# A change to a kernel

A Trainium2 kernel in raw Bass. Each change is traced through the code before it is run; then its result is given, and at the end why.

## The inputs

From the reference program:

~~~python
D_MODEL = 2048
BATCH = 1
SEQ = 256
DEPTH = 1
DEC_BATCH = 8
DEC_SEQ = 8
PAST_LEN = 1024
PAGE_SIZE = 128
N_HEADS = 16
HEAD_DIM = 64
KV_HEADS = 4
NSA_WIDTH = N_HEADS * HEAD_DIM
KV_WIDTH = KV_HEADS * HEAD_DIM
ROT_DIM = HEAD_DIM // 4
ROPE_THETA = 500000.0
L_CMP = 32
STRIDE = 16
CMP_R = L_CMP // STRIDE
CMP_HIDDEN = 128
L_SEL = 64
SEL_RATIO = L_SEL // STRIDE
SEL_INNER = (L_SEL - L_CMP) // STRIDE + 1
TOP_N = 16
WINDOW = 512
WIN_QB = 128
SEL_QB = 32
SGU_WIDTH = D_MODEL // 2
SGU_GROUPS = 8
SGU_GROUP_DIM = SGU_WIDTH // SGU_GROUPS
CHUNK = 128
MIX_WIDTH = NSA_WIDTH + SGU_WIDTH
IN_COLS = NSA_WIDTH + 6 * KV_WIDTH + 3 * N_HEADS + 2 * SGU_WIDTH
N_MEM = 256
MEM_HEADS = 4
MEM_HEAD_DIM = 128
MEM_WIDTH = MEM_HEADS * MEM_HEAD_DIM
N_GROUPS = 4
EXPERTS_PER_GROUP = 4
N_EXPERTS = N_GROUPS * EXPERTS_PER_GROUP
TOP_K_IN_GROUP = 2
EXPERT_FF = 512
EPS = 1e-6
NEG_INF = -1e30
BIG = 1e9
kernel_name = 'nsa_gmlp_hybrid_step'
~~~

The reference program's inputs, by name, type and shape:

~~~text
x_prompt: float32 [1, 256, 2048]
x_sample: float32 [8, 8, 2048]
cache_cmp_k: float32 [1, 80, 128, 4, 64]
cache_cmp_v: float32 [1, 80, 128, 4, 64]
cache_sel_k: float32 [1, 80, 128, 4, 64]
cache_sel_v: float32 [1, 80, 128, 4, 64]
cache_win_k: float32 [1, 8, 512, 4, 64]
cache_win_v: float32 [1, 8, 512, 4, 64]
cache_mem_k: float32 [1, 8, 256, 4, 128]
cache_mem_v: float32 [1, 8, 256, 4, 128]
page_table: int32 [8, 8]
mem_prompt: float32 [1, 256, 2048]
w_in: float32 [1, 2048, 4656]
g_attn_norm: float32 [1, 2048]
pe_cmp_k: float32 [1, 32, 64]
w_cmp_k1: float32 [1, 2048, 128]
w_cmp_k2: float32 [1, 128, 64]
pe_cmp_v: float32 [1, 32, 64]
w_cmp_v1: float32 [1, 2048, 128]
w_cmp_v2: float32 [1, 128, 64]
g_sgu_v: float32 [1, 1024]
w_sgu: float32 [1, 8, 128, 128]
b_sgu: float32 [1, 8, 128]
g_nsa_out: float32 [1, 1024]
g_sgu_out: float32 [1, 1024]
w_out: float32 [1, 2048, 2048]
g_mem_norm: float32 [1, 2048]
g_mem_src: float32 [1, 2048]
w_mem_q: float32 [1, 2048, 512]
w_mem_k: float32 [1, 2048, 512]
w_mem_v: float32 [1, 2048, 512]
w_mem_o: float32 [1, 512, 2048]
g_moe_norm: float32 [1, 2048]
w_router_group: float32 [1, 2048, 4]
w_router_expert: float32 [1, 2048, 16]
w_exp_gate: float32 [1, 16, 2048, 512]
w_exp_up: float32 [1, 16, 2048, 512]
w_exp_down: float32 [1, 16, 512, 2048]
g_final: float32 [2048]
~~~

## The kernel

This version passes the check below. Parts that the changes do not touch are left out, as marked.

~~~python
from contextlib import ExitStack, contextmanager
import concourse.bass as bass
import numpy as np
from concourse import mybir
F32 = mybir.dt.float32
I32 = mybir.dt.int32
ALU = mybir.AluOpType
ACT = mybir.ActivationFunctionType
AX = mybir.AxisListType.X
D = 2048
P = 128
KC = D // P
# ... lines 13 to 15 left out
NS = NB * NT
# ... lines 17 to 41 left out
NE = 16
# ... lines 43 to 48 left out
TILES = 3
def shape_constants():
    p = np.arange(P)
    rows = np.zeros((TILES, P))
    rows[0], rows[1] = p, P + p
    rows[2] = PAST + p % NT
# ... lines 55 to 91 left out
class Steps:
    def __init__(self, sem):
        self.sem, self.n, self.turn, self.eng = sem, 0, 0, None
    def on(self, eng):
        self.eng = eng
        return self
    def link(self, ins):
        self.n += 1
        ins.then_inc(self.sem, 1)
        self.eng.wait_ge(self.sem, self.turn + self.n)
    @contextmanager
    def loop(self, i, turns, per):
        start, self.turn = self.n, i * per
        yield
        assert self.n - start == per, self.n - start
        self.n, self.turn = start + turns * per, 0
def trunk(nc, A, out, scratch, const_at):
    top = ExitStack()
    with top:
        def sb(scope, name, shape, dt=F32):
            return scope.enter_context(nc.sbuf_tensor(name, shape, dt))
        kept_sems, phase_sems = [], []
        def sem(name, keep=False):
            handle = nc.alloc_semaphore(name=name)
            (kept_sems if keep else phase_sems).append(handle)
            return handle
# ... lines 118 to 151 left out
        def norm_transpose(tag, tiles, segs, stores=(), ahead=(), last=()):
# ... lines 153 to 156 left out
            with ExitStack() as scope:
# ... lines 158 to 175 left out
                def _(dve):
                    own = dve_steps.on(dve)
                    dve.wait_ge(squared, n * ns)
                    dve.tensor_scalar(ms[:, :], ms[:, :], 1.0 / width, EPS, ALU.mult, ALU.add).then_inc(scaled, 1)
# ... lines 180 to 190 left out
                    def drain(i):
                        for j in range(4):
                            dve.wait_ge(turned, 4 * i + j + 1)
                            dve.tensor_tensor(tiles[i][2][:, 4 * j:4 * j + 4, :],
                                              bank[(i % 2) * 4 + j].rearrange("p (c r) -> p c r", c=4),
                                              tiles[i][1][:, 4 * j:4 * j + 4].unsqueeze(2).to_broadcast([P, 4, P]),
                                              ALU.mult).then_inc(drained, 1)
                    for i in range(n + 1):
                        if i < n:
                            normalise(i)
                        if i >= 1:
                            drain(i - 1)
# ... lines 203 to 213 left out
                if stores or ahead or last:
                    @block.sync
                    def _(sp):
                        for dst, src, loaded in ahead:
                            sp.dma_start(dst, src).then_inc(loaded, 16)
                        for i, (dst, rows) in enumerate(stores):
                            sp.wait_ge(normed, ns * (i + 1))
                            sp.dma_start(dst, hn[0:rows, i % 2, :]).then_inc(stored[i % 2], 16)
# ... lines 222 to 226 left out
        def transpose_jobs(tag, jobs, loads=(), after=None):
# ... lines 228 to 230 left out
            with nc.Block() as block:
# ... lines 232 to 236 left out
                def _(pe):
                    if loads:
                        pe.wait_ge(loaded, 16 * len(loads))
# ... lines 240 to 248 left out
                def copies(eng, copy, v):
                    for n, (_, pairs) in enumerate(jobs):
                        if n % 2 != v:
                            continue
                        eng.wait_ge(turned[v], n // 2 + 1)
# ... lines 254 to 262 left out
        def project(tag, hT, toks, plan, wbuf, residual=False, chunks=KC, aside=None, first=None, x_loaded=None):
# ... lines 264 to 266 left out
            pairs, tile_of, peeled = plan
# ... lines 268 to 274 left out
            with nc.Block() as block:
                @block.sync
                def _(sp):
                    def load(u, i, w, width, dst):
                        sp.wait_ge(ready[u], i * toks)
                        sp.dma_start(wbuf[u][:, 0:chunks, 0:width], w).then_inc(loaded[u], 16)
# ... lines 281 to 316 left out
                def _(dve):
                    if x_loaded:
                        dve.wait_ge(*x_loaded)
                    def take(u, i, w, width, dst):
                        for r in range(0, toks) if residual else range(1, toks, 2):
                            dve.wait_ge(ready[u], i * toks + r + 1)
                            if residual:
                                dve.tensor_tensor(dst(r), bank[4 * u + r][:, 0:width], dst(r), ALU.add).then_inc(copied[u], 1)
# ... lines 325 to 379 left out
        with ExitStack() as scope:
# ... lines 381 to 383 left out
            with ExitStack() as inner:
# ... lines 385 to 410 left out
                def _(dve):
# ... lines 412 to 433 left out
                    dve.tensor_scalar(vms[:, :], vms[:, :], 1.0 / SW, EPS, ALU.mult, ALU.add).then_inc(v_scaled, 1)
# ... lines 435 to 479 left out
            for r in range(TILES):
                rows = slice(r * P, (r + 1) * P)
# ... lines 482 to 498 left out
        with ExitStack() as scope:
# ... lines 500 to 519 left out
            def turns(eng, body, own=None, per=0):
                with eng.Fori(0, NB // 2 - 1) as i:
                    with own.loop(i, NB // 2 - 1, per) if own else ExitStack():
                        for u in range(2):
                            body(i * 2 + u, u, i, 9)
                for turn in range(NB - 2, TURNS):
                    body(turn, turn % 2, turn // 2, TURNS - 1 - turn)
            with nc.Block() as block:
                @block.sync
                def _(sp):
# ... lines 530 to 538 left out
                    def load(turn, u, i, left):
                        name = ("cache_cmp_k", "cache_cmp_v")[u]
                        if u == 0 and not is_prompt(turn):
                            ids.clear()
                            for j in range(2 * NPG):
                                ids.append(sp.value_load(pages[0:1, bass.ds(i * 2 * NPG + j, 1)], min_val=0, max_val=A[name].shape[1] - 1))
                        for v in range(2):
                            sp.wait_ge(regrouped[v], turn)
                        rows = raw[:, :, :].rearrange("p v n -> p (v n)")
                        if is_prompt(turn):
                            src = out[("cmp_k_p", "cmp_v_p")[u]][0, 0].rearrange("(n s) g d -> n (s g d)", s=STRIDE)
                            for n in range(NSUBP):
                                sp.dma_start(rows[n:n + 1, :], src[n:n + 1, :]).then_inc(raw_loaded, 16)
                            return
                        for j in range(2 * NPG):
                            src = A[name][0, bass.ds(ids[j], 1)].rearrange("o (n s) g d -> (o n) (s g d)", s=STRIDE)
                            sp.dma_start(rows[8 * j:8 * j + 8, :], src).then_inc(raw_loaded, 16)
                    turns(sp, load)
                @block.tensor
                def _(pe):
# ... lines 559 to 581 left out
                    def step(turn, u, i, left):
                        if left > 0:
                            turn_blocks(turn + 1)
                        prompt = is_prompt(turn)
                        n = NSUBP if prompt else P
                        nk = NCP if prompt else NCS
                        groups = NG if prompt else 2 * NG
                        for v in range(2):
                            pe.wait_ge(sub_copied[v], turn * 4 + 4)
                        for q in range(8):
                            x = subT[:, u, q, 0:4 * n].rearrange("p (k n) -> p k n", k=groups)
                            for r in range(2):
                                mm = pe.matmul(bank[4][:, 0:groups * nk], w1[:, u, 8 * r + q, :], x[:, :, r:r + nk],
                                               start=(q == 0 and r == 0), stop=(q == 7 and r == 1))
                        mm.then_inc(hid_summed, 1)
                        pe.wait_ge(hid_ready, turn + 1)
                        pe.wait_ge(kv_kept, turn)
                        if u == 0:
                            mm = pe.matmul(bank[5][:, 0:groups * nk], w2k[:, :], hid[:, 0:groups * nk], start=True, stop=True)
                        else:
                            for k in range(groups):
                                mm = pe.matmul(bank[6][0:nk, HD * k:HD * k + HD], hid[:, nk * k:nk * k + nk], w2v[:, :],
                                               start=True, stop=True)
                        mm.then_inc(kv_made, 1)
                    turn_blocks(0)
                    turns(pe, step)
                def regroup(eng, copy, v, turn):
                    n = NSUBP if is_prompt(turn) else P
                    eng.wait_ge(raw_loaded, turn * 256 + 256)
                    eng.wait_ge(sub_turned[1][v], turn * 2)
                    copy(rawg[0:n, v, :].rearrange("p (g s d) -> p g s d", g=NG, d=HD),
                         raw[0:n, v, :].rearrange("p (s g d) -> p g s d", g=NG, d=HD)).then_inc(regrouped[v], 1)
                def copy_blocks(eng, copy, v, turn, u):
                    wide = 4 * (NSUBP if is_prompt(turn) else P)
                    for k in range(4):
                        q = 2 * k + v
                        eng.wait_ge(sub_turned[v][k // 2], turn * 2 + k % 2 + 1)
                        copy(subT[:, u, q, 0:wide], bank[q % 4][:, 0:wide]).then_inc(sub_copied[v], 1)
                @block.scalar
                def _(act):
                    def step(turn, u, i, left):
                        if left > 0:
                            copy_blocks(act, act.copy, 0, turn + 1, 1 - u)
                        if left > 1:
                            regroup(act, act.copy, 0, turn + 2)
                        cols = NG * NCP if is_prompt(turn) else 2 * NG * NCS
                        act.wait_ge(hid_summed, turn + 1)
                        act.wait_ge(kv_made, turn)
                        act.activation(hid[:, 0:cols], bank[4][:, 0:cols], ACT.Silu, bias=pe_bias[:, u:u + 1]).then_inc(hid_ready, 1)
# ... lines 631 to 636 left out
                def _(dve):
# ... lines 638 to 641 left out
                    def step(turn, u, i, left):
                        if left > 0:
                            copy_blocks(dve, dve.tensor_copy, 1, turn + 1, 1 - u)
                        if left > 1:
                            regroup(dve, dve.tensor_copy, 1, turn + 2)
                        prompt = is_prompt(turn)
                        dve.wait_ge(kv_made, turn + 1)
                        if u == 0:
                            n = NCP if prompt else 2 * NCS
                            for h in range(2):
                                rows = slice(64 * h, 64 * h + 64)
                                src = bank[5][rows, 0:NG * n].rearrange("p (c g n) -> p c g n", c=2, g=2)[:, :, h, :]
                                dst = kcT_p[rows, :, :] if prompt else kcT[rows, :, bass.ds(i * n, n)]
                                ins = dve.tensor_copy(dst, src)
                        elif prompt:
                            ins = dve.tensor_copy(vc_p[:, :], bank[6][0:NCP, 0:KVW])
                        else:
                            ins = dve.tensor_copy(vc[:, bass.ds(i * 2, 2), :].rearrange("p b (g d) -> p g b d", g=NG),
                                                  bank[6][0:NCS, :].rearrange("p (g b d) -> p g b d", g=NG, b=2))
                        ins.then_inc(kv_kept, 1)
# ... lines 662 to 671 left out
        with ExitStack() as scope:
# ... lines 673 to 680 left out
            with nc.Block() as block:
# ... lines 682 to 687 left out
                def _(dve):
# ... lines 689 to 691 left out
                    for src, dst in ((qT, q_bd), (qrT, qr_bd)):
                        for c in range(2):
                            for h in range(2):
                                rows = slice(64 * h, 64 * h + 64)
                                a = (2 * c + h) * 32
                                dve.tensor_copy(dst[rows, c, :, a:a + 32].rearrange("p b (j t) -> p j b t", j=NJ),
                                                src[rows, 4 * c:4 * c + 4, 256:256 + NS].rearrange("p j (b t) -> p j b t", b=NB)).then_inc(bd_ready, 1)
# ... lines 699 to 742 left out
        with ExitStack() as scope:
# ... lines 744 to 767 left out
            with nc.Block() as block:
                @block.sync
                def _(sp):
                    def load(b, u, i, left):
                        ids = [sp.value_load(pages[0:1, bass.ds(b * NPG + j, 1)], min_val=0, max_val=A["cache_sel_k"].shape[1] - 1)
                               for j in range(NPG)]
                        for kind in "kv":
                            if kind == "k":
                                sp.wait_ge(k_turned[1], b * 3)
                                to, done = k_in[:, :, :], k_loaded
                            else:
                                sp.wait_ge(o_made[u], i)
                                to, done = v_in[:, u, :, :], v_loaded[u]
                            for j in range(NPG):
                                sp.dma_start(to[:, j, :], A["cache_sel_" + kind][0, bass.ds(ids[j], 1)].rearrange("o p g d -> (o p) (g d)")).then_inc(done, 16)
                            sp.dma_start(to[:, NPG:12, :], A["cache_win_" + kind][0, bass.ds(b, 1)].rearrange("o (n p) g d -> p (o n) (g d)", p=P)).then_inc(done, 16)
# ... lines 784 to 789 left out
                def _(pe):
# ... lines 791 to 816 left out
                    def step(b, u, i, left):
# ... lines 818 to 847 left out
                def copy_keys(eng, copy, v, b):
                    for n, (c, m) in enumerate(KBLOCKS):
                        if n % 2 == v:
                            eng.wait_ge(k_turned[v], b * 3 + n // 2 + 1)
# ... lines 852 to 854 left out
                def _(act):
# ... lines 856 to 860 left out
                    def values(b):
                        act.copy(vc_now[:, :], vc[:, bass.ds(b, 1), :].rearrange("p o n -> p (o n)")).then_inc(vc_ready, 1)
# ... lines 863 to 866 left out
                    def step(b, u, i, left):
                        for n, blocks in enumerate(PBLOCKS):
                            act.wait_ge(p_turned, b * 4 + n + 1)
                            full = [k for k, x in enumerate(blocks) if x[2] == P]
                            part = [k for k, x in enumerate(blocks) if x[2] < P]
                            for k in part:
                                act.copy(pT[0:NS, blocks[k][0], :], bank[6 + n % 2][0:NS, k * P:k * P + P])
                            a, z, slot = full[0], full[-1] + 1, blocks[full[0]][0]
                            act.copy(pT[:, slot:slot + z - a, :], bank[6 + n % 2][:, a * P:z * P].rearrange("p (k r) -> p k r", r=P)).then_inc(p_copied, 1)
                        if left:
                            exps(b + 1, 1 - u)
                            act.wait_ge(o_made[u], i + 1)
                            values(b + 1)
                        if left > 1:
                            copy_keys(act, act.copy, 0, b + 2)
                    samples(act, step)
                @block.vector
                def _(dve):
                    own = dve_steps.on(dve)
                    one = lambda v: v.rearrange("p o n -> p (o n)")
                    def queries(b):
                        dve.tensor_copy(q_now[:, :, :], qr_bd[:, :, bass.ds(b, 1), :].rearrange("p c o r -> p c (o r)")).then_inc(q_ready, 1)
                    def take(b, u):
                        dve.wait_ge(key_scored, b + 1)
                        drop = one(drop_add[:, bass.ds(b, 1), :])
                        new = one(cst("new_add", to="p (b n) -> p b n", b=NB)[:, bass.ds(b, 1), :])
                        for a, width, src, mask in (
# ... lines 894 to 900 left out
                            ins = dve.scalar_tensor_tensor(out=dst, in0=src, scalar=SCALE, in1=mask, op0=ALU.mult, op1=ALU.add)
# ... lines 902 to 906 left out
                    def normalise(b, u):
                        dve.wait_ge(exp_ready, b * 2 + 2)
                        own.link(dve.reciprocal(s_sum[:, :], s_sum[:, :]))
                        own.link(dve.tensor_tensor(s_sum[:, :], s_sum[:, :], one(gates_ht[:, bass.ds(b, 1), 1:3]), ALU.mult))
                        for n, (a, z) in enumerate(BRANCHES):
                            dve.tensor_scalar(s[:, u, a:z], s[:, u, a:z], s_sum[:, n:n + 1], None, ALU.mult).then_inc(p_ready, 1)
                    def compressed(b):
                        dve.tensor_copy(pT[0:NCS, 14, :], one(cmp_pT[:, bass.ds(b, 1), :])).then_inc(cp_ready, 1)
# ... lines 915 to 921 left out
                    def step(b, u, i, left):
                        if left:
                            take(b + 1, 1 - u)
                            if left > 1:
                                queries(b + 2)
                            normalise(b + 1, 1 - u)
                        dve.wait_ge(o_made[u], i + 1)
                        for h in range(2):
                            rows = slice(64 * h, 64 * h + 64)
                            ins = dve.tensor_copy(
                                oT_s[rows, :, bass.ds(b * NT, NT)],
                                bank[3][rows, 256:384].rearrange("p (c g n) -> p c g n", c=2, g=2)[:, :, h, :].rearrange("p c (j t) -> p c j t", t=NT))
                        ins.then_inc(o_kept, 1)
                        if left:
                            compressed(b + 1)
                        if left > 1:
                            copy_keys(dve, dve.tensor_copy, 1, b + 2)
                    samples(dve, step, own, 4)
        end_of_era()
        mix_scope = top.enter_context(ExitStack())
        mix = mix_scope.enter_context(nc.sbuf_tensor("mix", [P, TILES, D], F32, side="right"))
        with ExitStack() as scope:
# ... lines 944 to 960 left out
            with nc.Block() as block:
                @block.tensor
                def _(pe):
                    def scores(n):
                        r, g, kind = STEPS[n]
                        c, half = g // 2, slice(64 * (g % 2), 64 * (g % 2) + 64)
                        keys, rows = (r + 1) * P, slice(r * P, r * P + P)
                        if n >= 2:
                            pe.wait_ge(s_taken, n - 1)
                        if kind == 0:
                            if n >= 2:
                                pe.wait_ge(o_taken, n - 1)
                            for j in range(NJ):
                                pe.matmul(bank[4][:, NCP * j:NCP * j + NCP], qT[half, 4 * c + j, rows], kcT_p[half, c, :],
                                          start=True, stop=True)
                        for j in range(NJ):
                            mm = pe.matmul(bank2[kind][:, SEQ * j:SEQ * j + keys], qrT[half, 4 * c + j, rows],
# ... lines 978 to 1037 left out
                def _(dve):
                    own = dve_steps.on(dve)
                    def take(n):
# ... lines 1041 to 1044 left out
                        if kind == 0:
                            c_add = cst("cmp_add", to="p (r k) -> p r k", r=2)[:, r, :].unsqueeze(1).to_broadcast([P, NJ, NCP])
                            dve.scalar_tensor_tensor(out=s_c[:, :, :], in0=bank[4][:, 0:NJ * NCP].rearrange("p (j k) -> p j k", j=NJ),
                                                     scalar=SCALE, in1=c_add, op0=ALU.mult, op1=ALU.add)
                        dve.scalar_tensor_tensor(out=s[:, kind, :, 0:keys], in0=bank2[kind][:, :].rearrange("p (j k) -> p j k", j=NJ)[:, :, 0:keys],
                                                 scalar=SCALE, in1=causal, op0=ALU.mult, op1=ALU.add).then_inc(s_taken, 1)
# ... lines 1051 to 1056 left out
                    def weigh(n):
# ... lines 1058 to 1077 left out
                        if kind == 0:
                            own.link(dve.tensor_tensor(o_part[:, 0, :], o_part[:, 0, :], o_part[:, 2, :], ALU.add))
                        else:
                            own.link(dve.tensor_tensor(mix[:, r, 256 * g:256 * g + 256], o_part[:, 0, :], o_part[:, 1, :], ALU.add))
# ... lines 1082 to 1086 left out
        with ExitStack() as scope:
# ... lines 1088 to 1102 left out
            transpose_jobs("sgu", jobs, loads=[(w_s[:, :, :], A["w_sgu"][0].rearrange("g t s -> t g s")), (b_s[:, :], A["b_sgu"][0])])
            masked, rep_made, bd_ready, mixed = (sem("sgu_" + x) for x in ("masked", "rep_made", "bd_ready", "mixed"))
            with nc.Block() as block:
# ... lines 1106 to 1109 left out
                def _(dve):
# ... lines 1111 to 1118 left out
                    for r in range(TILES):
                        rows = P if r < 2 else NS
                        dve.wait_ge(mixed, r + 1)
                        for g in range(SG):
                            bias = bT[:, g:g + 1] if r < 2 else rep[:, SG * NT + g:SG * NT + g + 1]
                            b = (0, 2, 5)[r] + g // 4
                            dve.scalar_tensor_tensor(out=mix[0:rows, r, SW + P * g:SW + P * g + P], in0=bank[b][0:rows, P * (g % 4):P * (g % 4) + P],
                                                     scalar=bias, in1=Z[0:rows, r, C_U + P * g:C_U + P * g + P], op0=ALU.add, op1=ALU.mult)
                @block.tensor
                def _(pe):
# ... lines 1129 to 1133 left out
                    for r in range(TILES):
                        rows = P if r < 2 else NS
                        if r == 2:
                            pe.wait_ge(bd_ready, SG)
                        for g in range(SG):
                            b = (0, 2, 5)[r] + g // 4
                            lhsT = wsT[:, g, :] if r < 2 else bd[:, g].rearrange("p b t -> p (b t)")
                            mm = pe.matmul(bank[b][0:rows, P * (g % 4):P * (g % 4) + P], lhsT,
                                           Z[0:rows, r, C_V + P * g:C_V + P * g + P], start=True, stop=True)
# ... lines 1143 to 1146 left out
        x = sb(top, "x", [P, TILES, D])
        x_again, w_out_loaded = sem("x_again"), sem("w_out_loaded")
        w_out_scope = top.enter_context(ExitStack())
# ... lines 1150 to 1161 left out
        with ExitStack() as scope:
            w_out = w_view("w_out")
            project("w_out", mixT, TILES, (2, lambda i, u: (w_out[:, :, bass.ds(i * 1024 + u * 512, 512)], 512,
                                                          lambda r: x[:, r, bass.ds(i * 1024 + u * 512, 512)]), []), wbuf, residual=True, first=w_out_loaded, x_loaded=(x_again, 32))
        w_out_scope.close()
        mix_scope.close()
        with ExitStack() as era:
            o_mT = sb(era, "o_mT", [P, MH, TILES * P])
            with ExitStack() as scope:
# ... lines 1171 to 1217 left out
                with nc.Block() as block:
# ... lines 1219 to 1257 left out
                    def copy_blocks(eng, copy, v, n):
                        for m, blocks in enumerate(BLOCKS[n]):
                            k = M_BEFORE[n] + m
                            if k % 2 == v:
                                eng.wait_ge(turned[v], k // 2 + 1)
# ... lines 1263 to 1291 left out
                            dve.tensor_tensor(s[:, 0:parts, :], s[:, 0:parts, :], stat[:, 1, 0:parts].unsqueeze(2).to_broadcast([P, parts, NMEM]),
                                              ALU.mult).then_inc(p_ready, 1)
                            copy_blocks(dve, dve.tensor_copy, 1, n)
                            dve.wait_ge(o_made, n + 1)
                            if n < 2:
                                ins = dve.tensor_copy(o_mT[:, :, n * P:(n + 1) * P], bank[4].rearrange("p (h r) -> p h r", h=MH))
                            else:
                                a = 256 + 32 * (n - 2)
                                ins = dve.tensor_copy(o_mT[:, :, a:a + 32], bank[4][:, 0:P].rearrange("p (h r) -> p h r", h=MH))
                            ins.then_inc(o_kept, 1)
                        dve.memset(o_mT[:, :, 256 + NS:], 0.0)
            with ExitStack() as scope:
                wbuf = [sb(scope, f"w_o{u}", [P, MH, 512]) for u in range(2)]
                w_o = A["w_mem_o"][0].rearrange("(c p) n -> p c n", p=P)
                project("w_mem_o", o_mT, TILES, (2, lambda i, u: (w_o[:, :, bass.ds(i * 1024 + u * 512, 512)], 512,
# ... lines 1307 to 1313 stand in the diff
        w_g = sb(top, "w_g", [P, KC, FF])
        w_u = sb(top, "w_u", [P, KC, FF])
        w_d = sb(top, "w_d", [P, 4, D])
        gu_loaded, gu_used, d_loaded, d_used = ([sem(f"e_{n}{q}") for q in range(4)] for n in ("gu_loaded", "gu_used", "d_loaded", "d_used"))
        def expert_loads(e):
            g = A["w_exp_gate"][0, bass.ds(e, 1)].rearrange("o (p c) f -> (o p) c f", c=KC)
            up = A["w_exp_up"][0, bass.ds(e, 1)].rearrange("o (p c) f -> (o p) c f", c=KC)
            d = A["w_exp_down"][0, bass.ds(e, 1)].rearrange("o (p c) n -> (o p) c n", c=4)
            quarters = []
            for q in range(4):
                cs = slice(4 * q, 4 * q + 4)
                quarters.append((gu_used[q], [(w_g[:, cs, :], g[:, cs, :], gu_loaded[q]), (w_u[:, cs, :], up[:, cs, :], gu_loaded[q])]))
            return quarters + [(d_used[q], [(w_d[:, q, :], d[:, q, :], d_loaded[q])]) for q in range(4)]
        with ExitStack() as scope:
# ... lines 1328 to 1330 left out
            norm_transpose("moe", [(x[:, r, :], gain_moe, hT[:, :, r * P:(r + 1) * P], None) for r in range(TILES)], [(0, D)],
                           ahead=[(w_r[:, :, 0:4], w_view("w_router_group"), wr_loaded), (w_r[:, :, 4:20], w_view("w_router_expert"), wr_loaded)],
                           last=[load for _, loads in expert_loads(0) for load in loads],
# ... lines 1334 to 1340 left out
            sel = sb(scope, "sel", [P, 3, TILES, NE])
            rank = sb(scope, "rank", [P, TILES, NE])
            pos = sb(scope, "pos", [P, 4, TILES])
            t16 = sb(scope, "t16", [P, TILES, NE])
            pos_i = sb(scope, "pos_i", [P, 2, TILES], I32)
            row = sb(scope, "row", [P, TILES, 2, 4])
            blank = sb(scope, "blank", [P, N_SLOT_TILES, 4])
            cnt = sb(scope, "cnt", [P, 4])
# ... lines 1349 to 1351 left out
            with nc.Block() as block:
                @block.tensor
                def _(pe):
# ... lines 1355 to 1361 left out
                    for r in range(TILES):
                        for q in range(r):
                            pe.matmul(bank[1][:, NE * r:NE * r + NE], cst("ones"), sel[:, 2, q, :], start=(q == 0), stop=False)
                        pe.matmul(bank[1][:, NE * r:NE * r + NE], cst("tri_strict"), sel[:, 2, r, :], start=(r == 0), stop=True)
                    for q in range(TILES):
                        mm = pe.matmul(bank[1][:, 3 * NE:4 * NE], cst("ones"), sel[:, 2, q, :], start=(q == 0), stop=(q == TILES - 1))
# ... lines 1368 to 1375 left out
                def _(dve):
                    own = dve_steps.on(dve)
                    L = own.link
                    wide = lambda v, k: v.unsqueeze(2).to_broadcast([P, TILES, k])
                    first = cst("first").unsqueeze(1).to_broadcast([P, TILES, 4])
                    L(dve.memset(blank[:, :, :], 0.0))
                    dve.tensor_scalar(blank[:, :, 2:3].rearrange("p n o -> p (n o)").bitcast(I32),
                                      cst("token")[:, 0:1].to_broadcast([P, N_SLOT_TILES]), float(2 * TILES * P), None, ALU.add).then_inc(blank_ready, 1)
                    dve.wait_ge(logits_made, 1)
                    L(dve.tensor_copy(lg[:, :, :], bank[0][:, 0:60].rearrange("p (r n) -> p r n", r=TILES)))
                    g = lg[:, :, 0:4]
                    def first_max(values, at_max, dst):
                        L(dve.tensor_tensor(dst, values, wide(at_max, 4), ALU.is_equal))
                        L(dve.tensor_tensor(dst, dst, first, ALU.mult))
                        L(dve.reduce_max(m[:, 7, :], dst, AX))
                        L(dve.tensor_tensor(dst, dst, wide(m[:, 7, :], 4), ALU.is_equal))
                    L(dve.reduce_max(m[:, 0, :], g, AX))
# ... lines 1393 to 1395 left out
                    L(dve.reduce_sum(m[:, 1, :], eg[:, :, :], AX))
                    L(dve.reciprocal(m[:, 1, :], m[:, 1, :]))
# ... lines 1398 to 1400 left out
                    L(ins)
                    L(dve.reduce_sum(fl[:, 0], t4[:, :, :, :], AX))
                    L(dve.reduce_max(m[:, 2, :], fl[:, 0], AX))
                    first_max(fl[:, 0], m[:, 2, :], oh[:, 1])
                    L(dve.scalar_tensor_tensor(out=fl[:, 1], in0=oh[:, 1], scalar=NEG, in1=fl[:, 0], op0=ALU.mult, op1=ALU.add))
                    L(dve.reduce_max(m[:, 3, :], fl[:, 1], AX))
# ... lines 1407 to 1412 left out
                    L(ins)
                    L(dve.tensor_tensor(sel[:, 2], sel[:, 0], sel[:, 1], ALU.add))
                    dve.tensor_tensor(sel[:, 2], sel[:, 2], wide(cst("valid"), NE), ALU.mult).then_inc(sel_ready, 1)
                    dve.wait_ge(e_exp, 1)
                    L(dve.tensor_scalar(m[:, 6, :], m[:, 5, :], 1.0, None, ALU.add))
                    L(dve.reciprocal(m[:, 6, :], m[:, 6, :]))
                    L(dve.tensor_tensor(row[:, :, 0, 1], m[:, 6, :], m[:, 1, :], ALU.mult))
                    L(dve.tensor_tensor(row[:, :, 1, 1], row[:, :, 0, 1], m[:, 5, :], ALU.mult))
                    dve.wait_ge(rank_made, 1)
                    L(dve.tensor_copy(rank[:, :, :], bank[1][:, 0:3 * NE].rearrange("p (r e) -> p r e", r=TILES)))
                    for k in range(2):
                        L(dve.tensor_tensor(t16[:, :, :], rank[:, :, :], sel[:, k], ALU.mult))
                        L(dve.reduce_sum(pos[:, 0, :], t16[:, :, :], AX))
                        L(dve.tensor_tensor(t16[:, :, :], cst("slot0").unsqueeze(1).to_broadcast([P, TILES, NE]), sel[:, k], ALU.mult))
                        L(dve.reduce_sum(pos[:, 1, :], t16[:, :, :], AX))
                        L(dve.tensor_tensor(pos[:, 1, :], pos[:, 1, :], pos[:, 0, :], ALU.add))
                        for n in range(1, TILES):
                            L(dve.tensor_scalar(pos[:, 2, :], pos[:, 0, :], n * P - 0.5, float((NE - 1) * P), ALU.is_gt, ALU.mult))
                            L(dve.tensor_tensor(pos[:, 1, :], pos[:, 1, :], pos[:, 2, :], ALU.add))
                        dve.tensor_copy(pos_i[:, k, :], pos[:, 1, :])
                        dve.tensor_copy(row[:, :, k, 0].bitcast(I32), cst("token"))
                        L(dve.tensor_scalar(row[:, :, k, 2].bitcast(I32), cst("token"), float(k * TILES * P), None, ALU.add))
                        L(dve.memset(row[:, :, k, 3], 0.0))
                    dve.sem_inc(rows_ready, 1)
                    L(dve.reduce_max(cnt[:, 0:1], bank[1][:, 3 * NE:4 * NE], AX))
# ... lines 1438 to 1444 stand in the diff
                    pool.dma_start(scratch["slots"].rearrange("(n p) c -> p n c", p=P), blank[:, :, :]).then_inc(blanked, 16)
                    pool.wait_ge(blanked, 16)
                    pool.wait_ge(rows_ready, 1)
                    for k in range(2):
                        for r in range(TILES):
                            rows = P if r < 2 else NS
                            pool.indirect_dma_start(out=scratch["slots"], out_offset=bass.IndirectOffsetOnAxis(ap=pos_i[0:rows, k, r:r + 1], axis=0),
                                                    in_=row[0:rows, r, k, :], in_offset=None).then_inc(slotted, 16)
                    pool.wait_ge(slotted, 16 * 2 * TILES)
                    pool.dma_start(slots[:, :, :], scratch["slots"].rearrange("(n p) c -> p n c", p=P)).then_inc(slots_loaded, 16)
        with ExitStack() as scope:
            gather_at = sb(scope, "gather_at", [P, 2, 1], I32)
            store_at = sb(scope, "store_at", [P, 1], I32)
            weight = sb(scope, "weight", [P, 1])
            slots_i = slots[:, :, :].rearrange("p n c -> p (n c)").bitcast(I32).rearrange("p (n c) -> p n c", c=4)
            rows_in = sb(scope, "rows_in", [P, 2, D])
            hT = sb(scope, "hT_e", [P, 2, KC, P])
            gate = sb(scope, "gate", [P, FF])
            act_w = sb(scope, "act_w", [P, FF])
            actT = sb(scope, "actT", [P, 4, P])
            y = sb(scope, "y", [P, D])
# ... lines 1466 to 1487 stand in the diff
                        pool.wait_ge(slot_ready, turn + 1)
                        pool.sem_inc(pool_passed, 1)
# ... lines 1490 to 1535 stand in the diff
                        for q in range(4):
                            pe.wait_ge(d_loaded[q], turn * 16 + 16)
# ... lines 1538 to 1583 stand in the diff
            junk = sb(scope, "f_junk", [P, D])
            ms = sb(scope, "f_ms", [P, TILES])
            gf_loaded, summed, squared, scaled, rooted, ready, stored = (sem("f_" + n) for n in (
                "gf_loaded", "summed", "squared", "scaled", "rooted", "ready", "stored"))
            y_loaded = [sem(f"f_y_loaded{r}") for r in range(TILES)]
            with nc.Block() as block:
                @block.sync
                def _(sp):
                    sp.dma_start(gf[:, :], A["g_final"].partition_broadcast(P)).then_inc(gf_loaded, 16)
                    n = sp.value_load(pairs[0:1, 0:1], min_val=NE // 2, max_val=TILES * NE // 2)
                    sp.wait_ge(y_stored, n * 32)
                    for r in range(TILES):
                        rows = P if r < 2 else NS
                        for k in range(2):
                            a = (k * TILES + r) * P
                            sp.dma_start(y2[0:rows, k, r, :], scratch["moe_y"][a:a + rows]).then_inc(y_loaded[r], 16)
# ... lines 1600 to 1606 left out
                def _(dve):
                    own = dve_steps.on(dve)
                    def add(r):
                        rows = P if r < 2 else NS
                        dve.wait_ge(y_loaded[r], 32)
                        own.link(dve.tensor_tensor(x[0:rows, r, :], x[0:rows, r, :], y2[0:rows, 0, r, :], ALU.add))
                        dve.tensor_tensor(x[0:rows, r, :], x[0:rows, r, :], y2[0:rows, 1, r, :], ALU.add).then_inc(summed, 1)
# ... lines 1614 to 1620 left out
                    for r in range(TILES + 1):
                        if r < TILES:
                            add(r)
                        if r >= 1:
                            finish(r - 1)
                        if r < TILES:
                            dve.wait_ge(squared, r + 1)
                            dve.tensor_scalar(ms[:, r:r + 1], ms[:, r:r + 1], 1.0 / D, EPS, ALU.mult, ALU.add).then_inc(scaled, 1)
# ... lines 1629 to 1642 left out
_SCRATCH = {"gates": (NS, 48), "hn": (SEQ + NS, D), "slots": ((3 * NE + 1) * P, 4), "moe_y": (2 * TILES * P, D)}
# ... lines 1644 to 1660 left out
~~~

## The check

Each version is built for the chip and then run in the instruction-level simulator with its race detector on. The run must end, and the outputs must be finite and agree with the reference within bounds. A version can fail by a data race, a semaphore race, a deadlock, NaN or inf, wrong values, a read of memory that it has not written, or a refusal by the build. The simulator fills memory that was never written with NaN and refuses most reads of bytes that still belong to an earlier tile. The race detector takes semaphore waits and drains, with what follows from them, as order. Queue order serves between TensorE's matmuls and transposes, except in the row-tile case below; on another engine it does not order a compute instruction's write after an earlier compute instruction's read, whatever the distance. It also counts as data races, when nothing orders them, two engines on one PSUM bank and 32-partition quadrant, reads included; two matmuls from different row tiles of one tiling mode into one bank and quadrant; and two Pool instructions in which different Q7 cores both read or both write the same 16 partitions, the cores being counted from each operand's start partition. A wait on an engine's compute instruction covers its earlier compute instructions. Most reads of SBUF or PSUM bytes last written under another tensor's name are refused, padding included.

## Change 1, to the kernel above

~~~diff
--- before.py
+++ after.py
@@ -1307,7 +1307,7 @@
                                                                 lambda r: x[:, r, bass.ds(i * 1024 + u * 512, 512)]), []), wbuf,
                         residual=True, chunks=MH)
         end_of_era()
-        pairs = sb(top, "pairs", [1, 1], I32)
+        pairs = sb(top, "pairs", [1, 2], I32)
         N_SLOT_TILES = TILES * NE + 1
         slots = sb(top, "slots", [P, N_SLOT_TILES, 4])
         slots_loaded = sem("slots_loaded")
@@ -1438,7 +1438,8 @@
                     L(dve.tensor_scalar(cnt[:, 1:2], cnt[:, 0:1], P + 0.5, None, ALU.is_gt))
                     L(dve.tensor_scalar(cnt[:, 2:3], cnt[:, 0:1], 2 * P + 0.5, None, ALU.is_gt))
                     L(dve.tensor_tensor(cnt[:, 1:2], cnt[:, 1:2], cnt[:, 2:3], ALU.add))
-                    L(dve.tensor_scalar(pairs[0:1, 0:1], cnt[0:1, 1:2], NE / 2.0, NE / 2.0, ALU.mult, ALU.add))
+                    for k in range(2):
+                        L(dve.tensor_scalar(pairs[0:1, k:k + 1], cnt[0:1, 1:2], NE / 2.0, NE / 2.0 - k, ALU.mult, ALU.add))
                 @block.gpsimd
                 def _(pool):
                     pool.wait_ge(blank_ready, 1)
@@ -1466,22 +1467,30 @@
             h_turned, h_copied, gu_made, silu_ready, act_ready, a_turned, a_copied, y_made, y_copied_a, y_copied_d, y_stored = (
                 sem("e_" + n) for n in ("h_turned", "h_copied", "gu_made", "silu_ready", "act_ready", "a_turned", "a_copied", "y_made",
                                         "y_copied_a", "y_copied_d", "y_stored"))
-            slot_ready = sem("e_slot_ready")
+            slot_ready, weight_ready = sem("e_slot_ready"), sem("e_weight_ready")
             gathered = [sem(f"e_gathered{v}") for v in range(2)]
-            def turns(eng, body):
-                n = eng.value_load(pairs[0:1, 0:1], min_val=NE // 2, max_val=TILES * NE // 2)
-                with eng.Fori(0, n) as i:
+            def steps(eng, body):
+                last = eng.value_load(pairs[0:1, 1:2], min_val=NE // 2 - 1, max_val=TILES * NE // 2 - 1)
+                with eng.Fori(0, last) as i:
                     for u in range(2):
-                        body(i * 2 + u, u, i)
+                        body(i * 2 + u, u, i, 2)
+                for u in range(2):
+                    body(last * 2 + u, u, last, 1 - u)
+                return last
             with nc.Block() as block:
                 @block.sync
                 def _(sp):
-                    n = sp.value_load(pairs[0:1, 0:1], min_val=NE // 2, max_val=TILES * NE // 2)
-                    with sp.Fori(1, n * 2) as turn:
-                        for used, loads in expert_loads(turn % NE):
+                    last = sp.value_load(pairs[0:1, 1:2], min_val=NE // 2 - 1, max_val=TILES * NE // 2 - 1)
+                    def load(quarters, turn):
+                        for used, loads in quarters:
                             sp.wait_ge(used, turn)
                             for dst, src, loaded in loads:
                                 sp.dma_start(dst, src).then_inc(loaded, 16)
+                    load(expert_loads(1)[:4], 1)
+                    with sp.Fori(1, last * 2 + 1) as turn:
+                        load(expert_loads((turn + 1) % NE)[:4], turn + 1)
+                        load(expert_loads(turn % NE)[4:], turn)
+                    load(expert_loads(NE - 1)[4:], last * 2 + 1)
                 @block.gpsimd
                 def _(pool):
                     def gather(turn, u):
@@ -1490,46 +1499,55 @@
                         pool.indirect_dma_start(out=rows_in[:, u, :], out_offset=None, in_=scratch["hn"],
                                                 in_offset=bass.IndirectOffsetOnAxis(ap=gather_at[:, u, :], axis=0)).then_inc(gathered[u], 16)
                     gather(0, 0)
-                    def step(turn, u, i):
-                        pool.wait_ge(h_turned, turn * 4)
-                        gather(turn + 1, 1 - u)
+                    gather(1, 1)
+                    pool.wait_ge(h_turned, 4)
+                    gather(2, 0)
+                    def step(turn, u, i, left):
+                        if left > 1:
+                            pool.wait_ge(h_turned, turn * 4 + 8)
+                            gather(turn + 3, 1 - u)
                         pool.wait_ge(y_copied_a, turn * 2 + 2)
                         pool.wait_ge(y_copied_d, turn * 2 + 2)
                         pool.sem_inc(pool_passed, 1)
                         pool.indirect_dma_start(out=scratch["moe_y"], out_offset=bass.IndirectOffsetOnAxis(ap=store_at[:, :], axis=0),
                                                 in_=y[:, :], in_offset=None, bounds_check=2 * TILES * P - 1, oob_is_err=False).then_inc(y_stored, 16)
-                    turns(pool, step)
-                    pool.wait_ge(gathered[0], 16)
+                    last = steps(pool, step)
+                    pool.wait_ge(gathered[0], last * 16 + 32)
                 @block.tensor
                 def _(pe):
                     def turn_rows(turn, u, i, quarters):
                         for q in quarters:
                             if q == 0:
                                 pe.wait_ge(gathered[u], i * 16 + 16)
-                            if q >= 2:
+                                if not isinstance(turn, int):
+                                    pe.wait_ge(a_copied, turn - 1)
+                            if q >= 2 or not isinstance(turn, int) or turn:
                                 pe.wait_ge(h_copied, turn * 4 + q - 1)
                             for k in range(4):
                                 mm = pe.transpose(bank[6 + q % 2][:, k * P:k * P + P], rows_in[:, u, 4 * q + k:D:KC], ident)
                             mm.then_inc(h_turned, 1)
-                    turn_rows(0, 0, 0, range(4))
-                    def step(turn, u, i):
+                    def gate_up(turn, u, rows):
                         pe.wait_ge(h_copied, turn * 4 + 4)
                         for q in range(4):
                             pe.wait_ge(gu_loaded[q], turn * 32 + 32)
                             for c in range(4 * q, 4 * q + 4):
                                 pe.matmul(bank[4], hT[:, u, c, :], w_g[:, c, :], start=(c == 0), stop=(c == KC - 1))
                                 mm = pe.matmul(bank[5], hT[:, u, c, :], w_u[:, c, :], start=(c == 0), stop=(c == KC - 1))
-                                if c == 12:
-                                    turn_rows(turn + 1, 1 - u, i + u, (0, 1))
-                                if c == 14:
-                                    turn_rows(turn + 1, 1 - u, i + u, (2,))
+                                if rows and c in (8, 10, 12):
+                                    rows({8: (0, 1), 10: (2,), 12: (3,)}[c])
                             mm.then_inc(gu_used[q], 1)
-                        turn_rows(turn + 1, 1 - u, i + u, (3,))
-                        pe.wait_ge(h_copied, turn * 4 + 7)
+                    def turn_activation(turn):
                         pe.wait_ge(act_ready, turn + 1)
                         for k in range(4):
                             mm = pe.transpose(bank[6][:, k * P:k * P + P], act_w[:, k:FF:4], ident)
                         mm.then_inc(a_turned, 1)
+                    turn_rows(0, 0, 0, range(4))
+                    gate_up(0, 0, lambda quarters: turn_rows(1, 1, 0, quarters))
+                    pe.wait_ge(h_copied, 8)
+                    turn_activation(0)
+                    def step(turn, u, i, left):
+                        if left:
+                            gate_up(turn + 1, 1 - u, (lambda quarters: turn_rows(turn + 2, u, i + 1, quarters)) if left > 1 else None)
                         pe.wait_ge(a_copied, turn + 1)
                         pe.wait_ge(y_copied_a, turn * 2)
                         pe.wait_ge(y_copied_d, turn * 2)
@@ -1538,46 +1556,69 @@
                             for n in range(4):
                                 mm = pe.matmul(bank[n], actT[:, q, :], w_d[:, q, 512 * n:512 * n + 512], start=(q == 0), stop=(q == 3))
                             mm.then_inc(d_used[q], 1)
-                    turns(pe, step)
+                        if left:
+                            if left > 1:
+                                pe.wait_ge(h_copied, turn * 4 + 11)
+                            turn_activation(turn + 1)
+                    steps(pe, step)
                 @block.scalar
                 def _(act):
-                    def step(turn, u, i):
+                    def silu(turn):
                         act.wait_ge(gu_used[3], turn + 1)
-                        act.wait_ge(act_ready, turn)
                         act.activation(gate[:, :], bank[4], ACT.Silu).then_inc(silu_ready, 1)
+                    def copy_activation(turn):
                         act.wait_ge(a_turned, turn + 1)
                         act.copy(actT[:, :, :], bank[6].rearrange("p (k r) -> p k r", k=4)).then_inc(a_copied, 1)
+                    silu(0)
+                    copy_activation(0)
+                    def step(turn, u, i, left):
+                        if left:
+                            act.wait_ge(act_ready, turn + 1)
+                            silu(turn + 1)
                         act.wait_ge(d_used[3], turn + 1)
                         act.wait_ge(y_stored, turn * 16)
                         for n in range(2):
                             act.copy(y[:, 512 * n:512 * n + 512], bank[n]).then_inc(y_copied_a, 1)
-                    turns(act, step)
+                        if left:
+                            copy_activation(turn + 1)
+                    steps(act, step)
                 @block.vector
                 def _(dve):
-                    def drain(turn, u, quarters):
-                        for q in quarters:
+                    one = lambda v: v.rearrange("p o c -> p (o c)")
+                    def gather_rows(turn, u):
+                        dve.tensor_copy(gather_at[:, u, :], one(slots_i[:, bass.ds(turn, 1), 0:1])).then_inc(slot_ready, 1)
+                    def drain(turn, u):
+                        for q in range(4):
                             dve.wait_ge(h_turned, turn * 4 + q + 1)
                             dve.tensor_tensor(hT[:, u, 4 * q:4 * q + 4, :], bank[6 + q % 2].rearrange("p (c r) -> p c r", c=4),
                                               gain_moe[:, 4 * q:4 * q + 4].unsqueeze(2).to_broadcast([P, 4, P]), ALU.mult).then_inc(h_copied, 1)
-                    dve.wait_ge(slots_loaded, 16)
-                    dve.tensor_copy(gather_at[:, 0, :], slots_i[:, 0, 0:1]).then_inc(slot_ready, 1)
-                    drain(0, 0, range(4))
-                    def step(turn, u, i):
-                        one = lambda v: v.rearrange("p o c -> p (o c)")
-                        dve.tensor_copy(weight[:, :], one(slots[:, bass.ds(turn, 1), 1:2]))
-                        dve.tensor_copy(gather_at[:, 1 - u, :], one(slots_i[:, bass.ds(turn + 1, 1), 0:1])).then_inc(slot_ready, 1)
-                        drain(turn + 1, 1 - u, (0, 1, 2))
-                        dve.wait_ge(slot_ready, turn + 2)
+                    def activate(turn):
+                        if not isinstance(turn, int):
+                            dve.wait_ge(act_ready, turn)
+                        dve.tensor_copy(weight[:, :], one(slots[:, bass.ds(turn, 1), 1:2])).then_inc(weight_ready, 1)
+                        dve.wait_ge(weight_ready, turn + 1)
                         dve.wait_ge(silu_ready, turn + 1)
                         dve.scalar_tensor_tensor(out=act_w[:, :], in0=bank[5], scalar=weight[:, :], in1=gate[:, :],
                                                  op0=ALU.mult, op1=ALU.mult).then_inc(act_ready, 1)
-                        drain(turn + 1, 1 - u, (3,))
+                    dve.wait_ge(slots_loaded, 16)
+                    gather_rows(0, 0)
+                    gather_rows(1, 1)
+                    drain(0, 0)
+                    gather_rows(2, 0)
+                    drain(1, 1)
+                    activate(0)
+                    def step(turn, u, i, left):
+                        if left > 1:
+                            gather_rows(turn + 3, 1 - u)
+                            drain(turn + 2, u)
+                        if left:
+                            activate(turn + 1)
                         dve.wait_ge(d_used[3], turn + 1)
                         dve.wait_ge(y_stored, turn * 16)
                         dve.tensor_copy(store_at[:, :], one(slots_i[:, bass.ds(turn, 1), 2:3]))
                         for n in range(2, 4):
                             dve.tensor_copy(y[:, 512 * n:512 * n + 512], bank[n]).then_inc(y_copied_d, 1)
-                    turns(dve, step)
+                    steps(dve, step)
         with ExitStack() as scope:
             y2 = sb(scope, "y2", [P, 2, TILES, D])
             gf = sb(scope, "gf", [P, D])
~~~

### Trace

1. Hunks in order.
- `pairs` grows from [1, 1] to [1, 2] int32.
- A two-trip loop writes `pairs[0:1, k:k+1]`, the second value one less.
- Semaphore `weight_ready` is added. `turns` becomes `steps`, which loops to `last` and peels the final two turns with `left` 1 and 0.
- SP loads gate/up quarters one turn ahead of down quarters.
- Pool gathers three turns ahead through `rows_in`, `gather_at` and `gathered`.
- PE splits into `turn_rows` (banks 6/7), `gate_up` (4/5), `turn_activation` (6) and down (0-3).
- ACT splits into `silu` and `copy_activation`.
- DVE splits into `gather_rows`, `drain` and `activate`.

2. `pairs`. With c = 0, 1 or 2 extra rounds, column 0 is 8+8c and column 1 is 7+8c. Both are exact in fp32, and both writes are linked. `last` lies in 7..23, matching `min_val` and `max_val`. The final block still reads column 0, n = last+1. Stores total 2·last+2 = 2n, so `y_stored` reaches 32n, the awaited value.

3. SP loads. Does each turn get its own expert? Gate/up: turn 0 was loaded by the `last=` list, turn 1 before the loop, and turns 2..2·last+1 in the loop. Down: turns 1..2·last in the loop, then 2·last+1 with expert NE-1. 2n-1 mod 16 = 15 since n is a multiple of 8. `load(quarters, turn)` waits `used >= turn`, so quarter q is overwritten only after turn-1's matmuls on it. Each `gu_loaded[q]` has at most one turn's two DMAs in flight, and the wait is for their full sum, `turn*32+32`. This meets the Trainium skill's warning about DMAs sharing a semaphore.

4. Can the SP order stall? The order is gu(1), gu(2), d(1), gu(3), d(2). PE runs gate_up(0), gate_up(1), down(0), gate_up(2), down(1). gu(2) needs gate_up(1), which needs only gu(1). d(1) needs down(0), which needs the earlier d(0). gu(3) needs gate_up(2), fed by gu(2). At the end d(2·last+1) waits `d_used >= last*2+1`, met by down(2·last). No cycle.

5. Gathers. The prologue does 0, 1, 2; the loop does turn+3 = 3..2·last+2. For last = 23 the top index is 48, and `slots` has 49 tiles. Is that spare tile written? `blank` covers all 49, and column 0 is zero, a legal row. Even gathers number last+2, so `last*16+32` is exact; odd ones number last+1, all consumed by PE.

6. `rows_in` reuse. Gather(2,0) waits `h_turned` 4, the end of rows 0. In step t gather(t+3, 1-u) replaces rows t+1 and waits 4t+8, the end of rows t+1. At t=0 that is 8; at t=10 it is 48 = 4·12. PE's row wait for T=t+2 is `(i+1)*16+16`: T=2 waits 32 on `gathered[0]`, T=3 waits 32 on `gathered[1]`. Every earlier gather on that semaphore was already awaited, so completions cannot mix.

7. `gather_at`. May DVE overwrite indices still being read? `gather_rows(2, 0)` follows `drain(0, 0)`, which waited on transposes that waited on gather 0. `gather_rows(turn + 3, 1 - u)` follows the drain of turn+1 by the same chain. Pool's `slot_ready >= turn+1` counts in-order increments: 1, 2, 3, then t+4. The order holds.

8. Banks 6 and 7. For rows T the waits are `h_copied` 4T-1 (T-1's q=2, bank 6), 4T (q=3, bank 7), 4T+1 and 4T+2. T=1 gives 3, 4, 5, 6. For T>=2, q=0 also waits `a_copied >= T-1`: T=2 waits 1, the copy of activation 0. `turn_activation(t+1)` waits `h_copied` 4t+11 = 4(t+2)+3, that slot's q=2 drain. In the prologue, 8 covers rows 1. In the peeled left=1 turn no newer rows exist, and `gate_up` already waited through that turn's q=3. ACT's bank 6 read ends before the next transposes and therefore before DVE's next drain. No collision is found.

9. Banks 4 and 5. gate_up(t+1) follows `turn_activation(t)`, which waited `act_ready >= t+1`. That covers DVE's bank 5 read, and through `silu_ready` ACT's bank 4 read. Interleaved transposes go to other banks, so they do not disturb accumulation flags. `mm` inside `turn_rows` is local, so `gu_used` stays attached to the up matmul of the quarter's last chunk.

10. `hT`. drain(t+2) overwrites `hT[:, u]`, read by gate_up(t). Its `h_turned` wait is met by transposes issued inside gate_up(t+1); the Trainium skill states that matmuls complete in program order. gate_up(t+1, 1-u) reads the other half after `h_copied` 4(t+1)+4. Safe.

11. `weight`, `gate`, `act_w`. The skill warns that DVE does not protect a same-engine read of a fresh scalar. `activate` waits `weight_ready >= turn+1` after the copy, and `act_ready >= turn` before rewriting it for turn>=1. Does `act_w` get rewritten while PE transposes it? `silu_ready` t+2 follows `gu_used[3]` t+2, incremented after turn_activation(t). `silu(t+1)` waits `act_ready >= t+1` before overwriting `gate`. Closed.

12. `actT`, `y`, `store_at`, banks 0-3. `copy_activation(t+1)` follows ACT's `d_used[3] >= t+1`, so down(t) has read `actT`. Down(t) waits both y copies of t-1 at 2t. `y` and `store_at` are rewritten after `y_stored >= 16t`; Pool's `y_copied_d` wait also covers the earlier `store_at` copy.

13. Stall by hand. Prologue: DVE supplies indices 0 and 1, PE turns rows 0, DVE drains, PE runs gate_up(0) with rows 1, and DVE drains 1 and activates 0 after silu(0). PE transposes; ACT copies. Step 0: Pool gather(2) preceded the loop, so rows 2 arrive; DVE drains 2 within gate_up(1), silu(1) follows, then activate(1); PE runs down(0) without needing anything later from DVE. ACT and DVE evacuate, Pool stores. Middle t=10: rows 12 need gather(12), issued in Pool step 9 ahead of store 9. Pool's wait there is `h_turned` 44, rows 10, turned in PE step 8. Last: left=1 runs gate_up(2·last+1), down(2·last), activation(2·last+1); left=0 only drains down and stores. Every engine agrees on these guards.

14. Legality. `one(...)` yields [P,1] for both constant and register turns. Peeled indices reach last*2+1 <= 47. Whether the single added semaphore fits cannot be totalled from the printed lines; growth is one.

15. No fault is found. The riskiest sharing is bank 6, between row transposes and activation transposes; `pe.wait_ge(a_copied, turn - 1)` and `pe.wait_ge(h_copied, turn * 4 + 11)` close both directions. The forecast is that the version passes.

Verdict before the run: it passes the check (chance of passing: 88 in 100).

### Result

The version passed the check.

## Why change 1 passed

A near version failed with a data race:

~~~text
RaceCondition: Single-core race (core 0)
WRITE(weight) without proper synchronization with prior op READ(weight) which is DVE instruction #878, but this WRITE is only synchronized with DVE instructions through #877.
[cut]
~~~

From that version to this one (the hunks that bear on the fault; 5 others are left out):

~~~diff
--- before.py
+++ after.py
@@ -1593,4 +1594,6 @@
                                               gain_moe[:, 4 * q:4 * q + 4].unsqueeze(2).to_broadcast([P, 4, P]), ALU.mult).then_inc(h_copied, 1)
                     def activate(turn):
+                        if not isinstance(turn, int):
+                            dve.wait_ge(act_ready, turn)
                         dve.tensor_copy(weight[:, :], one(slots[:, bass.ds(turn, 1), 1:2])).then_inc(weight_ready, 1)
                         dve.wait_ge(weight_ready, turn + 1)
~~~

The easiest break is the reuse of the one `weight` buffer in `activate`. `scalar_tensor_tensor` reads it as a scalar, and the next turn's `tensor_copy` rewrites it on the same engine. The check's rule decides: outside TensorE, queue order does not order a compute instruction's write after an earlier compute instruction's read. The message shows that rule applied, with READ #878 and coverage only through #877.

Before the change, each DVE step reached `dve.wait_ge(d_used[3], turn + 1)` after its read of `weight` and before the next turn's rewrite. That count follows PE's `act_ready` wait, so it covered the read. The pipelined code calls `activate(turn + 1)` ahead of that wait.

In the looped turns, `drain(turn + 2, u)` still gives cover: its transposes wait `a_copied >= turn + 1`, which follows `act_ready >= turn + 1`. In the peeled turn with `left` 1 there is no drain. The last DVE wait on `d_used[3]` is then for `last * 2`, and PE issues that down projection before `turn_activation(last * 2)`. The near version's race is likely there; the message names the buffer, not the turn.

`dve.wait_ge(act_ready, turn)` closes it: for turn `last*2+1` it demands `last*2+1` increments, activations 0 to `last*2`. Turn 0 has no earlier read. The near version lacks this wait; its 5 other hunks are not printed, so nothing more can be said of them here.

On a chip. No chip run of this version is shown, and a pass in the simulator leaves that open.

The trace in hindsight. The forecast was right. Step 11 decided it: it names `act_ready >= turn` before the rewrite of `weight`, the wait whose absence gave the near version its race. Recounted: 2·last+2 stores, last+2 even gathers, top index 48 of 49 tiles, and the bank 6 waits 4T-1 and 4t+11 all hold. Step 15 ranked bank 6 as riskiest; the near run points to `weight`, above all in the peeled turn without a drain, which step 11 did not single out. Step 14 left the semaphore total open because lines are left out; the build's success settles it. The pass also agrees with the bank 6 and gather chains of steps 6 and 8.

To carry over. When software pipelining moves a rewrite of a single-buffered DVE scalar ahead of the wait that covered its last read, look for a wait that still covers that read. Check the peeled final turns separately, since a dropped drain there can remove cover that the loop had.
